# A change to a kernel

A Trainium2 kernel in Tile. Each change is traced through the code before it is run; then its result is given, and at the end why.

## The inputs

From the reference program:

~~~python
D_MODEL = 2048
BATCH = 1
SEQ = 2048
DEPTH = 1
DEC_BATCH = 8
DEC_SEQ = 8
PAST_LEN = 16384
PAGE_SIZE = 128
D_MIX = D_MODEL
LRU_WIDTH = D_MIX // 2
LRU_HEADS = 8
LRU_HEAD_DIM = LRU_WIDTH // LRU_HEADS
LRU_C = 8.0
CONV_WIDTH = 4
SGU_WIDTH = D_MIX - LRU_WIDTH
SGU_HEADS = 8
SGU_HEAD_DIM = SGU_WIDTH // SGU_HEADS
CHUNK = 128
PROJ_WIDTH = 2 * LRU_WIDTH + 3 * SGU_WIDTH
EPS = 1e-6
kernel_name = "hymba_rglru_chunk_sgu_decode_step"
_drawn_inputs = setup_inputs
def setup_inputs(seed: int = 0) -> dict:
    key = jax.random.key(seed)
    ks = jax.random.split(key, 20)
    f32 = jnp.float32
    a_c = jax.random.uniform(ks[9], (DEPTH, LRU_WIDTH), f32, 0.9, 0.999)
    a = a_c ** (1.0 / LRU_C)
    lam = jnp.log(a) - jnp.log1p(-a)
    return {
        "x_prompt": jax.random.normal(ks[0], (BATCH, SEQ, D_MODEL), f32),
        "x_sample": jax.random.normal(ks[1], (DEC_BATCH, DEC_SEQ, D_MODEL), f32),
        "state_rglru_conv": jax.random.normal(ks[2], (DEPTH, DEC_BATCH, CONV_WIDTH - 1, LRU_WIDTH), f32),
        "state_rglru_h": 0.5 * jax.random.normal(ks[3], (DEPTH, DEC_BATCH, LRU_WIDTH), f32),
        "pre_norm_g": 1.0 + 0.02 * jax.random.normal(ks[4], (DEPTH, D_MODEL), f32),
        "post_norm_g": 1.0 + 0.02 * jax.random.normal(ks[5], (DEPTH, D_MODEL), f32),
        "w_in": jax.random.normal(ks[6], (DEPTH, D_MODEL, PROJ_WIDTH), f32) * D_MODEL ** -0.5,
        "conv_w": jax.random.normal(ks[7], (DEPTH, CONV_WIDTH, LRU_WIDTH), f32) * CONV_WIDTH ** -0.5,
        "conv_b": 0.01 * jax.random.normal(ks[8], (DEPTH, LRU_WIDTH), f32),
        "w_rgate": jax.random.normal(ks[10], (DEPTH, LRU_HEADS, LRU_HEAD_DIM, LRU_HEAD_DIM), f32) * LRU_HEAD_DIM ** -0.5,
        "b_rgate": 0.01 * jax.random.normal(ks[11], (DEPTH, LRU_HEADS, LRU_HEAD_DIM), f32),
        "w_igate": jax.random.normal(ks[12], (DEPTH, LRU_HEADS, LRU_HEAD_DIM, LRU_HEAD_DIM), f32) * LRU_HEAD_DIM ** -0.5,
        "b_igate": 0.01 * jax.random.normal(ks[13], (DEPTH, LRU_HEADS, LRU_HEAD_DIM), f32),
        "lru_lambda": lam,
        "sgu_norm_g": 1.0 + 0.02 * jax.random.normal(ks[14], (DEPTH, SGU_WIDTH), f32),
        "w_spatial": jax.random.normal(ks[15], (DEPTH, SGU_HEADS, CHUNK, CHUNK), f32) * CHUNK ** -0.5,
        "b_spatial": 1.0 + 0.02 * jax.random.normal(ks[16], (DEPTH, SGU_HEADS, CHUNK), f32),
        "w_out": jax.random.normal(ks[17], (DEPTH, D_MIX, D_MODEL), f32) * D_MIX ** -0.5,
    }
def setup_inputs(seed=0):
    import zlib
    import numpy as np
    out = dict(_drawn_inputs(seed))
    spreads = {}
    factors = {'post_norm_g': 10.944,
     'b_rgate': 22.653,
     'b_igate': 8.0,
     'sgu_norm_g': 8.181,
     'b_spatial': 14.913}
    for name, (base, spread) in spreads.items():
        noise = np.random.default_rng([zlib.crc32(name.encode()), seed]).standard_normal(out[name].shape)
        drawn = base * np.exp(spread * noise) if base else spread * noise
        out[name] = __import__('jax').numpy.asarray(drawn.astype(out[name].dtype))
    for name, factor in factors.items():
        out[name] = (out[name] * factor).astype(out[name].dtype)
    return out
~~~

## The kernel

This version passes the check below. Parts that the changes do not touch are left out, as marked.

~~~python
from collections import defaultdict
from contextlib import ExitStack
import concourse.bass as bass
import concourse.tile as tile
from concourse import mybir
from concourse.masks import make_identity
from concourse._compat import with_exitstack
F32 = mybir.dt.float32
F32R = mybir.dt.float32r
AF = mybir.ActivationFunctionType
ALU = mybir.AluOpType
AX = mybir.AxisListType
P = 128
D = 2048
KT = D // P
NH = 8
EPS = 1e-6
PROMPT = 2048
NS = 8
LS = 8
SAMP = NS * LS
TP = 512
TH = TP // 2
NG = PROMPT // TP
# ... lines 25 to 27 left out
HALF = KT // 2
Q = 512
W = 1024
DW = 516
CUTS = [slice(0, 256), slice(256, 512), slice(512, 1024)]
HOIST = 50
SPREAD = (2, 5, 8, 11)
LOOK = 3
# ... lines 36 to 43 stand in the diff
    PSUM = bass.MemoryType.PSUM
    cp = ctx.enter_context(tc.tile_pool(name="cp", bufs=1))
    wp = ctx.enter_context(tc.tile_pool(name="wp", bufs=3))
    mp = ctx.enter_context(tc.tile_pool(name="mp", bufs=2))
    dp = ctx.enter_context(tc.tile_pool(name="dp", bufs=13))
    hp = ctx.enter_context(tc.tile_pool(name="hp", bufs=1, space=bass.MemoryType.DRAM))
    ps_g = ctx.enter_context(tc.tile_pool(name="ps_g", bufs=6, space=PSUM))
    ps_a = ctx.enter_context(tc.tile_pool(name="ps_a", bufs=2, space=PSUM))
    first = ExitStack()
    zp = first.enter_context(tc.tile_pool(name="zp", bufs=KT))
    gp = first.enter_context(tc.tile_pool(name="gp", bufs=1))
    bp = first.enter_context(tc.tile_pool(name="bp", bufs=14))
    def blk(name, dt=F32):
        return bp.tile([P, T0 + 3], dt, tag="blk", name=name)
    def dbl(name, dt=F32):
        return dp.tile([P, 2, DW], dt, tag="dbl", name=name)
# ... lines 60 to 72 left out
    side = nc.gpsimd
    def load_consts():
# ... lines 75 to 86 left out
        later(nc.gpsimd.dma_start(bsb, bass.AP(tensor=b.tensor, offset=b.offset, ap=[[0, P], [P, NH], [1, P]])))
# ... lines 88 to 92 left out
    def decay_rate():
        lam = cv[:, C_LAM:C_LAM + NH]
        t = [gp.tile([P, NH], F32, name=f"lm{i}") for i in range(5)]
        later(nc.vector.tensor_scalar(t[0], lam, -1.0, 0.0, op0=ALU.mult, op1=ALU.max))
        later(nc.scalar.activation(t[1], lam, AF.Abs))
        nc.scalar.activation(t[1], t[1], AF.Exp, scale=-1.0)
        nc.vector.tensor_scalar(t[2], t[1], 2.0, None, op0=ALU.add)
# ... lines 100 to 102 left out
        nc.vector.tensor_scalar(t[4], t[3], 1.0 / 21.0, None, op0=ALU.mult)
        for n in range(19, 1, -2):
            nc.vector.scalar_tensor_tensor(t[4], t[4], 1.0 / n, t[3], op0=ALU.add, op1=ALU.mult)
        nc.vector.scalar_tensor_tensor(t[4], t[4], 1.0, t[2], op0=ALU.add, op1=ALU.mult)
        nc.vector.scalar_tensor_tensor(t[4], t[4], 2.0, t[0], op0=ALU.mult, op1=ALU.add)
        pos = cp.tile([P, NH], F32, name="rate_p")
        neg = cp.tile([P, NH], F32, name="rate_n")
        nc.vector.tensor_scalar(pos, t[4], 8.0, None, op0=ALU.mult)
        nc.vector.tensor_scalar(neg, t[4], -8.0, None, op0=ALU.mult)
# ... lines 112 to 116 left out
    state = {}
    def rsqrt_small(ss, n, out, name):
        w = ss.shape[-1]
        s = mp.tile([P, 2, 8], F32, tag="rsm", name=f"rsm{name}")
        m, q = s[:ss.shape[0], 0, :w], s[:ss.shape[0], 1, :w]
        nc.vector.tensor_scalar(m, ss, 1.0 / n, EPS, op0=ALU.mult, op1=ALU.add)
# ... lines 123 to 126 left out
        nc.vector.tensor_scalar(q, q, -0.5, 1.5, op0=ALU.mult, op1=ALU.add)
        nc.vector.tensor_mul(out, out, q)
    def split(src, hi, lo, scale=None):
        if scale is None:
            nc.scalar.activation(hi, src, AF.Copy)
            nc.vector.tensor_sub(lo, src, hi.bitcast(F32))
        else:
            nc.scalar.activation(hi, src, AF.Copy, scale=scale)
            nc.vector.scalar_tensor_tensor(lo, src, scale, hi.bitcast(F32), op0=ALU.mult, op1=ALU.subtract)
    queue = []
    done = {"load": 0, "hi": 0, "lo": 0}
    def cuts_of(n):
        return CUTS if n < 2 else [slice(0, W)]
    def load_one(n):
        key, src = queue[n]
        src = src()
        raw = wp.tile([P, W], F32, tag="wraw", name="wraw" + "_".join(str(x) for x in key))
        for sl in cuts_of(n):
            nc.sync.dma_start(raw[:, sl], src[:, sl])
        state["raw", key] = raw
    def hi_one(n):
        key = queue[n][0]
        raw = state["raw", key]
        h = wp.tile([P, W], F32R, tag="wh", name="wh" + "_".join(str(x) for x in key))
        for sl in cuts_of(n):
            nc.scalar.activation(h[:, sl], raw[:, sl], AF.Copy)
        state["wh", key] = h
    def lo_one(n):
        key = queue[n][0]
        raw, h = state.pop(("raw", key)), state.pop(("wh", key))
        l = wp.tile([P, W], F32R, tag="wl", name="wl" + "_".join(str(x) for x in key))
        for sl in cuts_of(n):
            nc.vector.tensor_sub(l[:, sl], raw[:, sl], h[:, sl].bitcast(F32))
# ... lines 160 to 177 left out
    def quadrants(unit):
        kind, j, u = unit
        if kind == "c":
            return {"B11": cm_src("w_in", j, 0), "B21": cm_src("w_in", j, 1),
                    "B12": cm_src("w_in", j + 1, 0), "B22": cm_src("w_in", j + 1, 1)}
        return {"B11": tm_src(kind, 2 * j, u), "B21": tm_src(kind, 2 * j, 4 + u),
                "B12": tm_src(kind, 2 * j + 1, u), "B22": tm_src(kind, 2 * j + 1, 4 + u)}
    sums = {}
    def make_sums(unit):
# ... lines 187 to 189 left out
        for b in ("B11", "B12", "B22", "B21"):
            t[b] = flat(dbl(f"p{b}{nm}"), W)
            side.dma_start(t[b], src[b])
        def put(k, x):
            sums[unit, k] = hp.tile([P, W], F32, name=f"{k}_{nm}")
            side.dma_start(sums[unit, k], x)
        nc.vector.tensor_add(t["B11"], t["B11"], t["B12"])
        put("P1", t["B11"])
        nc.vector.tensor_add(t["B12"], t["B12"], t["B22"])
        put("P3", t["B12"])
        nc.vector.tensor_add(t["B22"], t["B22"], t["B11"])
        put("P2", t["B22"])
        nc.vector.tensor_add(t["B21"], t["B21"], t["B22"])
        put("P4", t["B21"])
# ... lines 204 to 207 left out
    def row_rstd(acc, name):
        st = mp.tile([P, 5], F32, tag="rsS", name=f"rsS{name}")
        rt = mp.tile([P, 5], F32, tag="rsT", name=f"rsT{name}")
        rb = (mp if name[0] == "o" else gp).tile([P, T0], F32, tag=f"rsB{name}", name=f"rsB{name}", bufs=1)
# ... lines 212 to 216 left out
        with tc.high_priority(offset=HOIST):
# ... lines 218 to 220 left out
        with tc.high_priority(offset=HOIST):
            nc.vector.memset(st[:, 4:5], 0.0)
        with tc.high_priority(offset=HOIST):
            nc.vector.tensor_mul(dg[:SAMP, TP:T0], p2[:SAMP, :SAMP], ident[:SAMP, :SAMP])
        with tc.high_priority(offset=HOIST):
            nc.vector.reduce_sum(st[:, :4], d4, axis=AX.X)
        with tc.high_priority(offset=HOIST):
            nc.vector.reduce_sum(st[:SAMP, 4:5], dg[:SAMP, TP:T0], axis=AX.X)
        with tc.high_priority(offset=HOIST):
# ... lines 230 to 235 left out
        with tc.high_priority(offset=HOIST):
# ... lines 237 to 239 left out
        with tc.high_priority(offset=HOIST):
            nc.vector.tensor_copy(rb[:, :TP], p)
        with tc.high_priority(offset=HOIST):
# ... lines 243 to 245 left out
        with tc.high_priority(offset=HOIST):
# ... lines 247 to 250 left out
    def add_squares(key, k, src, name, dve=False):
# ... lines 252 to 283 left out
    def is_v(job):
        return job[0] == "v"
# ... lines 286 to 294 left out
        job, i = piece
# ... lines 296 to 303 left out
        job, i = piece
# ... lines 305 to 334 left out
    def on_xr(job):
        _, h = job
        xr = blk(f"xr0_{h}")
# ... lines 338 to 351 left out
    def gate_weights(g, hp_):
# ... lines 353 to 356 left out
    def gate_weights_split(g, hp_):
# ... lines 358 to 388 left out
        state[kind, h] = s
    def lru0(hs):
        t = T0
        R, I, A, C, X = {}, {}, {}, {}, {}
# ... lines 393 to 405 left out
        for h in hs:
# ... lines 407 to 411 left out
            tmp = mp.tile([P, NS], F32, tag="ah", name=f"ah{h}")
# ... lines 413 to 422 left out
            nc.vector.tensor_mul(X[h], X[h], state.pop(("gr", h))[:, :t])
# ... lines 424 to 426 left out
    def on_v0(job):
        _, b = job
# ... lines 429 to 432 left out
        for c, p in enumerate(banks(job)):
# ... lines 434 to 437 left out
            nc.scalar.activation(v[:n, :Q], p[:n], AF.Gelu_apprx_tanh, scale=state["rxT"][:n, c:c + 1])
            state["vn", c, b] = v
        for c in range(NC0):
            n = min(P, T0 - c * P)
            s = blk(f"vq0_{c}_{b}")
            nc.scalar.activation(s[:n, :Q], state["vn", c, b][:n, :Q], AF.Square, accum_out=ss[:n, c, b:b + 1])
    def norm_v0():
        ss = state["vss"]
        sv = mp.tile([P, 5], F32, tag="vsv", name="vsv0")
        rv = mp.tile([P, 5], F32, tag="vrv", name="vrv0")
        nc.vector.tensor_add(sv, ss[:, :, 0], ss[:, :, 1])
        rsqrt_small(sv, NH * P, rv, "v0")
        for c in range(NC0):
            n = min(P, T0 - c * P)
            for b in range(2):
                v = state["vn", c, b]
                nc.vector.tensor_scalar(v[:n, :Q], v[:n, :Q], rv[:n, c:c + 1], None, op0=ALU.mult)
        gs = a["sgu_g"]
        for b in range(2):
            gb = blk(f"gb{b}")[:SAMP, :Q]
            nc.gpsimd.dma_start(gb, bass.AP(tensor=gs.tensor, offset=gs.offset + b * Q, ap=[[0, SAMP], [1, Q]]))
            nc.vector.tensor_mul(gb, gb, state["vn", 4, b][:SAMP, :Q])
            nc.gpsimd.dma_start(a["o_v"][:, b * Q:(b + 1) * Q], gb)
    def on_u0(job):
        _, j = job
# ... lines 463 to 465 left out
        nc.scalar.activation(u[:, :T0], u[:, :T0], AF.Gelu_apprx_tanh)
        nc.gpsimd.tensor_mul(u[:, :T0], u[:, :T0], state.pop(("gs", h))[:, :T0])
# ... lines 468 to 475 left out
    def spatial_dve(h, p, s):
        b = bsb[:, h:h + 1, :].to_broadcast([P, TP // P, P])
        nc.vector.scalar_tensor_tensor(s.rearrange("p (c t) -> p c t", t=P),
                                       p.rearrange("p (c t) -> p c t", t=P), col(C_SG, h), b,
                                       op0=ALU.mult, op1=ALU.add)
    def spatial0(h):
# ... lines 482 to 489 left out
        nc.vector.scalar_tensor_tensor(s[:, TP:t].rearrange("p (s l) -> p s l", s=NS),
                                       p2[:, :SAMP].rearrange("p (s l) -> p s l", s=NS),
                                       col(C_SG, h), b2, op0=ALU.mult, op1=ALU.add)
        u = state.pop(("u", h))
        nc.vector.tensor_mul(u[:, :t], u[:, :t], s[:, :t])
        if h < 6:
            sp = hp.tile([P, T0], F32, name=f"cat0_{NH + h}")
            side.dma_start(sp, u[:, :t])
# ... lines 498 to 500 left out
    def on_out0(job):
        _, j = job
        o = blk(f"o0_{j}") if j < 11 else flat(dbl(f"o0_{j}"), T0)
        for p, of, n in cm_banks(job):
# ... lines 505 to 507 left out
        side.dma_start(sp, o[:, :T0])
        state["o0", j] = sp
    def finish0_load(j):
        o = state["fin", j] = flat(dbl(f"fo0_{j}"), T0)
        side.dma_start(o, state.pop(("o0", j)))
    def finish0_scale(j):
        o = state["fin", j]
        nc.vector.scalar_tensor_tensor(o, o, col(C_POST, j), state["roB"], op0=ALU.mult, op1=ALU.mult)
    def finish0_add(j):
        side.dma_start(state["fin", j], a["x0"][j], accum_op=ALU.add)
    def finish0_store(j):
        side.dma_start(a["y0"][j], state.pop(("fin", j)))
    def stat_load(g, n):
        c, b = divmod(n, 2)
        x = flat(dbl(f"xs{g}_{c}_{b}"), W)
        side.dma_start(x, a[f"xt{g}"][c * P:(c + 1) * P, b * W:(b + 1) * W])
        state["xs", g, n] = x
    def stat_sum(g, n):
        c, b = divmod(n, 2)
        if n == 0:
            state["xss", g] = mp.tile([P, 4, 2], F32, tag="xss", name=f"xss{g}")
        x = state.pop(("xs", g, n))
        nc.scalar.activation(x, x, AF.Square, accum_out=state["xss", g][:, c, b:b + 1])
    def stat_rstd(g):
        sv = mp.tile([P, 4], F32, tag="xsv", name=f"xsv{g}")
        rt = mp.tile([P, 4], F32, tag="xrt", name=f"xrt{g}")
        nc.vector.reduce_sum(sv, state["xss", g], axis=AX.X)
        rsqrt_small(sv, D, rt, f"x{g}")
        state["xd", g] = d = dbl(f"xd{g}")
# ... lines 537 to 545 left out
    def z_raw(g, j):
        x = dbl(f"xr{g}_{j}")
        side.dma_start(x[:, :, :TP], a[f"x{g}"][2 * j:2 * j + 2].rearrange("k p t -> p k t"))
        state["R", g, j] = x
    def z_norm(g, j, rows=(0, 1)):
        x = state["R", g, j]
        for i in rows:
            nc.vector.scalar_tensor_tensor(x[:, i, :TP], x[:, i, :TP], col(C_PRE, 2 * j + i), state["rB", g],
                                           op0=ALU.mult, op1=ALU.mult)
    def parts(key, j):
        lo, hi = state[(*key, j)], state.get((*key, 4 + j))
        q = {"A11": lo[:, :, :TH], "A21": lo[:, :, TH:TP]}
        if hi is not None:
            q["A12"], q["A22"] = hi[:, :, :TH], hi[:, :, TH:TP]
        return q
    PLACE = {"A11": "A11", "A22": "A22", "E": "A22", "A12": "A12", "D3": "A21", "D1": "A11", "F": "A12"}
    def pre(key, c, j):
        q = parts(key, j)
        if c == "D3":
            nc.vector.tensor_sub(q["A21"], q["A11"], q["A21"])
        elif c == "E":
            nc.vector.tensor_add(q["A22"], q["A21"], q["A22"])
        elif c == "D1":
            nc.vector.tensor_sub(q["A11"], q["A11"], q["A22"])
        elif c == "F":
            nc.vector.tensor_sub(q["A12"], q["A12"], q["A22"])
    def z_hi(key, c, j):
        nm = "".join(str(x) for x in key)
        t = (zhi if c in ("A11", "A22") else zlo).tile([P, 2, 2, TH], F32R, tag=f"z{c}", name=f"{nm}{c}_{j}")
        nc.scalar.activation(t[:, 0], parts(key, j)[PLACE[c]], AF.Copy)
# ... lines 576 to 579 left out
    def mm_quad(unit_pair, r, p, bk):
        h, l = state["w", unit_pair]
        out = bk[:, p * TH:(p + 1) * TH]
        cont = PROD[r] in ("B21", "B22")
        for kk in range(HALF):
            t = state["Z", ACTS[r], kk // 2]
            zh, zl = t[:, 0, kk % 2], t[:, 1, kk % 2]
            wh, wl = h[:, kk * P:(kk + 1) * P], l[:, kk * P:(kk + 1) * P]
            for n_pass, (w, zz) in enumerate(((wh, zh), (wh, zl), (wl, zh))):
                nc.tensor.matmul(out, w, zz, start=(not cont and p == 0 and kk == 0 and n_pass == 0),
                                 stop=(kk == HALF - 1 and n_pass == 2), skip_group_check=True)
    def mm_wide(key, r, u, bks):
        h, l = state["w", key]
        cont = PROD[r] in ("B21", "B22")
        for kl in range(2):
            kk = 2 * u + kl
            t = state["Z", ACTS[r], kk // 2]
            wh, wl = h[:, kl * Q:(kl + 1) * Q], l[:, kl * Q:(kl + 1) * Q]
            for b in range(2):
                zh, zl = (t[:, i, kk % 2, b * P:(b + 1) * P] for i in range(2))
                for n_pass, (zz, w) in enumerate(((zh, wh), (zh, wl), (zl, wh))):
                    nc.tensor.matmul(bks[b], zz, w, start=(not cont and kk == 0 and n_pass == 0),
                                     stop=(kk == HALF - 1 and n_pass == 2), skip_group_check=True)
    BANK = {"B11": "a", "P4": "e", "P2": "b", "B21": "a", "P3": "c", "P1": "d", "B22": "d"}
    def evac(r, bk, tmp, put):
# ... lines 605 to 619 stand in the diff
    early, tasks, late = defaultdict(list), defaultdict(list), defaultdict(list)
    def at2(s, f, *args):
        tasks[s].append((f, *args))
    def quad(g, name, unit_pairs, put):
        bks, tmp = {}, {}
        def mm(r, p, key):
            b = BANK[PROD[r]]
            if p == 0 and b not in bks:
                bks[b] = bank(f"q{g}{name}{b}")
            mm_quad(key, r, p, bks[b])
# ... lines 630 to 636 stand in the diff
                key = (g, *u, k)
                steps2.append((mm, r, p, key))
            early[len(steps2)].append((take_product, r))
    def wide(g, name, kind, q, put):
        bks, tmp = {}, {}
        def mm(r, u, key):
            b = BANK[PROD[r]]
            if u == 0 and b not in bks:
                bks[b] = [bank(f"w{g}{name}{b}{i}") for i in range(2)]
            mm_wide(key, r, u, bks[b])
# ... lines 647 to 656 stand in the diff
            for i in range(2):
                early[len(steps2) + (i if k != "P1" else 0)].append((take_product, r, i))
    def take(dst, ps, other, op, func=None):
        if op is None:
            nc.scalar.activation(dst, ps, func or AF.Copy)
            return
# ... lines 663 to 679 stand in the diff
            state["xc", g, hp_] = dbl(f"xc{g}_{hp_}")
        xr, xc = state["xr", g, hp_][:, i], state["xc", g, hp_][:, i]
        nc.scalar.activation(xc[:, :TP], xr[:, :TP], AF.Identity, bias=col(C_CB, hp_ + i), scale=col(C_CW, hp_ + i))
    def conv_tap(g, hp_, i, k):
        xr, xc = state["xr", g, hp_][:, i], state["xc", g, hp_][:, i]
        nc.vector.scalar_tensor_tensor(xc[:, :TP], xr[:, k:k + TP], col(C_CW + 8 * k, hp_ + i), xc[:, :TP],
                                       op0=ALU.mult, op1=ALU.add)
        if i == 1 and k == 3:
            nc.vector.tensor_copy(ccar[:, hp_:hp_ + 2, :], state.pop(("xr", g, hp_))[:, :, TP:TP + 3])
# ... lines 689 to 691 left out
    def gate_hi(g, hp_):
        xh = dbl(f"xch{g}_{hp_}", F32R)
        nc.scalar.activation(xh[:, :, :TP], state["xc", g, hp_][:, :, :TP], AF.Copy)
        state["xh", g, hp_] = xh
    def gate_lo(g, hp_):
        xl = dbl(f"xcl{g}_{hp_}", F32R)
# ... lines 698 to 700 left out
    def gate_mm(g, hp_, w):
        xh, xl = state["xh", g, hp_], state["xl", g, hp_]
        ws = slice(w * P, (w + 1) * P)
        for i in range(2):
            w2h, w2l = state["gw", hp_ + i]
            state["gp", i] = p = aux(f"g{w}_{g}_{hp_ + i}")
            for n_pass, (ww, xx) in enumerate(((w2h, xh), (w2h, xl), (w2l, xh))):
                nc.tensor.matmul(p, ww[:, ws], xx[:, i, :TP], start=n_pass == 0, stop=n_pass == 2)
    def gate_sig(g, hp_, w):
        nm, b = (("r", C_BR), ("i", C_BI))[w]
        t = state[nm, g, hp_] = dbl(f"{nm}{g}_{hp_}")
        for i in range(2):
            nc.scalar.activation(t[:, i, :TP], state.pop(("gp", i)), AF.Sigmoid, bias=col(b, hp_ + i))
    def lru_tanh(g, hp_):
        R, t = state["r", g, hp_], dbl(f"t{g}_{hp_}")
# ... lines 716 to 722 left out
    def lru_sq(g, hp_):
        q = state["q", g, hp_] = dbl(f"q{g}_{hp_}")
        nc.scalar.activation(q[:, :, :TP], state["r", g, hp_][:, :, :TP], AF.Square)
    def lru_mult(g, hp_):
        t = state["t", g, hp_][:, :, :TP]
        nc.vector.scalar_tensor_tensor(t, state.pop(("q", g, hp_))[:, :, :TP], 1.0, t, op0=ALU.add, op1=ALU.mult)
    def mul(dst, src):
        d = state[dst][:, :, :TP]
        nc.vector.tensor_mul(d, d, state[src][:, :, :TP])
    def lru_scan(g, hp_, i):
        h = hp_ + i
        X = state["xc", g, hp_]
        nc.vector.tensor_tensor_scan(X[:, i, :TP], state["r", g, hp_][:, i, :TP], state["i", g, hp_][:, i, :TP],
                                     hcar[:, h:h + 1], op0=ALU.mult, op1=ALU.add)
        nc.vector.tensor_copy(hcar[:, h:h + 1], X[:, i, TP - 1:TP])
    def lru_end(g, hp_):
        mul(("xc", g, hp_), ("gr", g, hp_))
# ... lines 740 to 746 stand in the diff
                if (half, 0) not in fresh:
# ... lines 748 to 757 stand in the diff
        return put
    def norm_v(g):
        sv = mp.tile([P, 4], F32, tag="vsv", name=f"vsv{g}")
        rv = state["rv", g] = mp.tile([P, 4], F32, tag="vrv", name=f"vrv{g}")
        nc.vector.reduce_sum(sv, state["vss", g], axis=AX.X)
        rsqrt_small(sv, NH * P, rv, f"v{g}")
    def scale_v(g, b):
        for c in range(4):
# ... lines 766 to 779 stand in the diff
    def spatial_take(g, hp_, i):
        if i == 0:
            state["s", g, hp_] = dbl(f"s{g}_{hp_}")
        spatial_dve(hp_ + i, state["sp"], state["s", g, hp_][:, i, :TP])
    def end_u(g, hp_):
        mul(("u", g, hp_), ("gs", g, hp_))
# ... lines 786 to 792 stand in the diff
                if half not in fresh:
# ... lines 794 to 807 stand in the diff
                state["osp", g, half, qq] = sp
        return put
    def out_rstd(g):
        sv = mp.tile([P, 4], F32, tag="osv", name=f"osv{g}")
# ... lines 812 to 834 stand in the diff
    def finish_store(g, half, qq):
        side.dma_start(rows("y", g, half, qq), state.pop(("fin", g, half, qq))[:, :, :Q])
    def last_finish(g, c, qq):
# ... lines 838 to 844 stand in the diff
    for hp_ in range(0, NH, 2):
        jobs += [("xr", hp_), ("xr", hp_ + 1), ("gr", NH + hp_), ("gr", NH + hp_ + 1)]
    jobs += [("v", 0), ("v", 1)]
    for h in range(0, NH, 2):
        jobs += [("gs", 4 * NH + h), ("gs", 4 * NH + h + 1), ("u", 2 * NH + h), ("u", 2 * NH + h + 1)]
    jobs += [("out", j) for j in range(KT)]
    steps = []
    for job in jobs:
        kind, j = job
        pcs = [(job, i) for i in range(KT // 2 if is_v(job) else 2)]
        if job == ("xr", 0):
            other = ("xr", 1)
            steps += [[pcs[0], (other, 0)], [pcs[1]], [(other, 1)]]
        elif job == ("xr", 1):
            continue
        else:
            steps += [[p] for p in pcs]
    for s in steps:
        for job, i in s:
            kind, j = job
            if is_v(job):
# ... lines 866 to 868 left out
            queue.append(((0, *job, i), src))
    XG = [[("c", h, 0), ("c", NH + h, 0)] for h in range(0, NH, 2)]
    UG = [[("c", 2 * NH + h, 0), ("c", 4 * NH + h, 0)] for h in range(0, NH, 2)]
    for g in range(1, NG):
        def add_quad(us):
            for k in PROD:
                for u in us:
                    queue.append(((g, *u, k), prod_src(u, k)))
        def add_wide(kind, q):
            for k in PROD:
                for u in range(4):
                    queue.append(((g, kind, q, u, k), prod_src((kind, q, u), k)))
# ... lines 881 to 887 left out
    pos_of = {key: n for n, (key, _) in enumerate(queue)}
    handlers = {"xr": on_xr, "gr": on_silu, "gs": on_silu, "v": on_v0, "u": on_u0, "out": on_out0}
    mid = {}
    plan = {job: [(handlers[job[0]], job)] for job in jobs}
    def at(job, f, *args):
        plan[job].append((f, *args))
    f0, f1, f2 = jobs[:3]
    plan[f0], plan[f1] = [], []
    plan[f2] = [(norm_a, "x")]
    mid[jobs[3]] = [(norm_b, "x")] + [(handlers[f[0]], f) for f in (f0, f1, f2)] + [(gate_in0, 0), (gate_in0, 1)]
    for hp_ in range(0, NH, 2):
        i = jobs.index(("gr", NH + hp_ + 1))
        if hp_ == 0:
            i += 1
        else:
            at(jobs[i - 1], gate_in0, hp_)
            at(jobs[i - 1], gate_in0, hp_ + 1)
        plan[jobs[i]] = [(gate_mm0, hp_), (gate_mm0, hp_ + 1)] + plan[jobs[i]]
        at(jobs[i + 1], lru0, (hp_, hp_ + 1))
    at(("v", 1), norm_v0)
    for h in range(NH - 2):
        at(("gs", 4 * NH + h + 2), spatial0, h)
# ... lines 910 to 922 stand in the diff
    z_load(0)
    make_identity(nc, ident)
    nc.vector.memset(ones, 1.0)
    warm = cp.tile([P, 1], F32, name="warm")
    nc.scalar.activation(warm, ones[:, :1], AF.Copy)
    prep_to(1)
    for k in range(KT):
        for n in (1, 2) if k == 0 else range(k + 2, min(k + 3, KT)):
            z_load(n)
        z_do(k)
        for n, kk in ((2, 0), (3, 5), (4, 9)):
            if k == kk:
# ... lines 935 to 941 stand in the diff
        for job, i in step:
            if i == 0:
                for f, *args in mid.get(job, []):
                    f(*args)
            if i == (KT // 2 - 1 if is_v(job) else 1):
                for f, *args in plan[job]:
                    f(*args)
    nc.gpsimd.dma_start(a["o_cs"], ncs)
    nc.gpsimd.dma_start(a["o_hs"], nhs)
    first.close()
    zlo = ctx.enter_context(tc.tile_pool(name="zlo", bufs=4, reuse_waits="tile"))
    zhi = ctx.enter_context(tc.tile_pool(name="zhi", bufs=4, reuse_waits="tile"))
    for c in ACTS:
        for j in range(4):
            if c == "E":
                pre(("R", 1), "D3", j)
            if c in ("E", "D1", "F"):
                pre(("R", 1), c, j)
            z_hi(("R", 1), c, j)
            z_lo(("R", 1), c, j)
    def combine(key, c, j, s):
        at2(s, z_hi, key, c, j)
        at2(s + 1, z_lo, key, c, j)
    for g in range(1, NG):
        G = len(steps2)
        V, U, O, R2 = G + 56, G + 84, G + 140, G + 168
# ... lines 968 to 975 stand in the diff
                at2(e + 1 + m // 2, conv_tap, *k, m // 3, 1 + m % 3)
            at2(e + 4, gate_hi, *k)
            at2(e + 5, gate_lo, *k)
            at2(e + 6, act, ("gr", *k), AF.Silu)
            late[e + 6].append((gate_mm, *k, 0))
            at2(e + 7, gate_sig, *k, 0)
            late[e + 8].append((gate_mm, *k, 1))
# ... lines 983 to 985 left out
            for t, (f, *args) in zip(ts, ((mul, ("i", *k), ("xc", *k)), (lru_exp, *k), (lru_sq, *k), (lru_mult, *k),
                                          (act, ("t", *k), AF.Sqrt), (mul, ("i", *k), ("t", *k)),
                                          (lru_scan, *k, 0), (lru_scan, *k, 1), (lru_end, *k))):
                at2(e + t, f, *args)
        wide(g, "v", "w_v", 0, put_v(g))
        if g == 1:
            for j in range(KT):
                t = 4 + 3 * j // 2 if j < 10 else V + 11 + 2 * (j - 10)
                at2(t, finish0_load, j)
                t = max(t + 3, 9)
                at2(t, finish0_scale, j)
# ... lines 997 to 1008 stand in the diff
        for n, us in enumerate(UG):
            quad(g, f"ug{n}", us, put_ug(g, 2 * n))
            e, k = len(steps2), (g, 2 * n)
            for i in range(2):
                late[e - 10 + 2 * i].append((spatial_prod, *k, i))
                at2(e - 9 + 2 * i, spatial_take, *k, i)
            at2(e + 1, act, ("u", *k), AF.Gelu_apprx_tanh)
            at2(e + 2, mul, ("u", *k), ("s", *k))
            at2(e + 3, act, ("gs", *k), AF.Silu)
            at2(e + 4, end_u, *k)
# ... lines 1019 to 1040 stand in the diff
        if g + 1 < NG:
            for n in range(8):
                at2(O + 2 + 3 * n // 2, stat_load, g + 1, n)
                at2(O + 5 + 3 * n // 2, stat_sum, g + 1, n)
            at2(O + 18, stat_rstd, g + 1)
            late[O + 19].append((stat_spread, g + 1))
            at2(O + 20, stat_take, g + 1)
            for j in range(8):
                at2(O + 18 + j, z_raw, g + 1, j)
                for i in range(2):
                    at2(O + 22 + 2 * j + i, z_norm, g + 1, j, (i,))
            key = ("R", g + 1)
            for j in range(4):
# ... lines 1054 to 1066 stand in the diff
    base = pos_of[steps2[0][3]]
    with tc.manual_schedule():
        for s in range(len(steps2) + 4):
            upto("load", base + s + LOADS)
            upto("hi", base + s + LOOK)
            for f, *args in early[s] + tasks[s]:
                f(*args)
            upto("lo", base + s + LOOK)
            if s < len(steps2):
                f, *args = steps2[s]
                f(*args)
            for f, *args in late[s]:
# ... lines 1079 to 1085 stand in the diff
    nc.gpsimd.dma_start(a["o_hp"], hcar)
def _layout(inp):
    import numpy as np
    f = {k: np.asarray(v) for k, v in inp.items()}
    xs = f["x_sample"].reshape(SAMP, D)
    xpr = f["x_prompt"][0]
    ins = {}
    for g in range(NG):
# ... lines 1094 to 1104 left out
    def wrow(w):
        n = w.shape[1] // Q
        return np.ascontiguousarray(w.reshape(KT // 2, 2, P, n, Q).transpose(3, 0, 2, 1, 4))
# ... lines 1108 to 1124 left out
def kernel(**inputs):
# ... lines 1126 to 1133 left out
    outs = {f"y{g}": (TP, D) if g else (KT, P, T0) for g in range(NG)}
    outs.update(o_cp=(P, NH, 3), o_hp=(P, NH), o_cs=(P, NH, NS, 3), o_hs=(P, NH, NS), o_v=(SAMP, NH * P))
# ... lines 1136 to 1140 left out
    y0 = r["y0"].reshape(D, T0).T
    yp = np.concatenate([y0[:TP]] + [r[f"y{g}"] for g in range(1, NG)], axis=0)[None]
    ysm = y0[TP:].reshape(NS, LS, D)
# ... lines 1144 to 1149 left out
~~~

## The check

Each version is built for the chip and then run in the instruction-level simulator with its race detector on. The run must end, and the outputs must be finite and agree with the reference within bounds. A version can fail by a data race, a semaphore race, a deadlock, NaN or inf, wrong values, a read of memory that it has not written, or a refusal by the build. The simulator fills memory that was never written with NaN and refuses most reads of bytes that still belong to an earlier tile. Tile gives a tile its slot at its first write; tiles of one tag take their slots in the order in which the code first writes them, while other ready work may be reordered; a deadlock over slots is found when the kernel is built.

## Change 1, to the kernel above

~~~diff
--- before.py
+++ after.py
@@ -36,8 +36,8 @@
 LOADS = 6
 C_PRE, C_POST, C_CW, C_CB, C_BR, C_BI, C_LAM, C_SG = 0, 16, 32, 64, 72, 80, 88, 96
 C_N = 104
-PROD = ["B11", "P4", "P2", "B21", "P3", "P1", "B22"]
-ACTS = ["A11", "A22", "E", "A12", "D3", "D1", "F"]
+PROD = ["B11", "P4", "B21", "P2", "P1", "P3", "B22"]
+ACTS = ["A11", "A22", "A12", "E", "D1", "D3", "F"]
 @with_exitstack
 def hybrid_layer(ctx: ExitStack, tc: tile.TileContext, a):
     nc = tc.nc
@@ -605,15 +605,16 @@
         k = PROD[r]
         if k == "B11":
             nc.scalar.activation(tmp["U"], bk["a"], AF.Copy)
+        elif k == "B21":
+            put(0, 0, bk["a"], None, None)
         elif k == "P2":
             nc.vector.tensor_sub(tmp["U"], bk["b"], tmp["U"])
-        elif k == "B21":
-            put(0, 0, bk["a"], None, None)
+        elif k == "P1":
+            nc.scalar.activation(tmp["D"], bk["d"], AF.Copy)
         elif k == "P3":
-            nc.vector.tensor_sub(tmp["W"], tmp["U"], bk["c"])
-            put(0, 1, bk["e"], tmp["W"], ALU.subtract)
-        elif k == "P1":
-            put(1, 1, bk["d"], tmp["W"], ALU.add)
+            w = put(0, 1, tmp["U"], bk["c"], ALU.subtract, False)
+            put(1, 1, w, tmp["D"], ALU.add)
+            put(0, 1, bk["e"], w, ALU.subtract)
         elif k == "B22":
             put(1, 0, bk["d"], tmp["U"], ALU.add)
     steps2 = []
@@ -630,7 +631,7 @@
         def take_product(r):
             if r == 0:
                 t = dbl(f"uw{g}{name}")
-                tmp.update(U=t[:, 0, :TP], W=t[:, 1, :TP])
+                tmp.update(U=t[:, 0, :TP], D=t[:, 1, :TP])
             evac(r, bks, tmp, put)
         for r, k in enumerate(PROD):
             for p, u in enumerate(unit_pairs):
@@ -647,10 +648,10 @@
         def take_product(r, i):
             if i == 0 and r == 0:
                 tmp["U"] = dbl(f"U{g}{name}")
-            elif i == 0 and PROD[r] == "P3":
-                tmp["W"] = dbl(f"W{g}{name}")
+            elif i == 0 and PROD[r] == "P1":
+                tmp["D"] = dbl(f"D{g}{name}")
             evac(r, {x: y[i] for x, y in bks.items()}, {x: y[:, i, :TP] for x, y in tmp.items()},
-                 lambda n, half, ps, other, op: put(n, half, i, ps, other, op, tmp))
+                 lambda n, half, *args: put(n, half, i, tmp, *args))
         for r, k in enumerate(PROD):
             for u in range(4):
                 steps2.append((mm, r, u, (g, kind, q, u, k)))
@@ -663,17 +664,21 @@
         nc.vector.tensor_tensor(dst, ps, other, op=op)
         if func is not None:
             nc.scalar.activation(dst, dst, func)
+    def two(x):
+        return x if isinstance(x, list) or x is None else [x[:, :TH], x[:, TH:]]
+    def take_two(dst, ps, other, op):
+        for i in range(2):
+            take(dst[i], two(ps)[i], None if other is None else two(other)[i], op)
+        return dst
     def put_xg(g, hp_):
-        def put(n, half, ps, other, op):
+        def put(n, half, ps, other, op, last=True):
             if n == 0 and half == 0:
                 xr = state["xr", g, hp_] = dbl(f"xr{g}_{hp_}")
                 state["gr", g, hp_] = dbl(f"gr{g}_{hp_}")
                 nc.vector.tensor_copy(xr[:, :, :3], ccar[:, hp_:hp_ + 2, :])
             xr, gr = state["xr", g, hp_], state["gr", g, hp_]
             sl = slice(half * TH, (half + 1) * TH)
-            o = (lambda i: None) if other is None else (lambda i: other[:, i * TH:(i + 1) * TH])
-            take(xr[:, n, 3 + half * TH:3 + (half + 1) * TH], ps[:, :TH], o(0), op)
-            take(gr[:, n, sl], ps[:, TH:], o(1), op)
+            return take_two([xr[:, n, 3 + half * TH:3 + (half + 1) * TH], gr[:, n, sl]], ps, other, op)
         return put
     def conv_first(g, hp_, i):
         if i == 0:
@@ -740,7 +745,7 @@
         state["C", g, hp_ // 2] = state["xc", g, hp_]
     def put_v(g):
         fresh = {}
-        def put(n, half, i, ps, other, op, tmp):
+        def put(n, half, i, tmp, ps, other, op, last=True):
             if ("vss", g) not in state:
                 state["vss", g] = mp.tile([P, 4, 2], F32, tag="vss", name=f"vss{g}")
             if n == 0:
@@ -748,10 +753,12 @@
                     fresh[half, 0] = dbl(f"vn{g}_{half}")
                 t = fresh[half, 0]
             else:
-                t = tmp["U" if half == 0 else "W"]
+                t = tmp["U" if half == 0 else "D"]
             c = 2 * half + i
             v = t[:, i, :Q]
-            take(v, ps, other, op, AF.Gelu_apprx_tanh)
+            take(v, ps, other, op, AF.Gelu_apprx_tanh if last else None)
+            if not last:
+                return v
             state["vn", c, n] = v
             s = mp.tile([P, Q], F32, tag="junk", name=f"vq{g}_{c}_{n}", bufs=1)
             nc.scalar.activation(s, v, AF.Square, accum_out=state["vss", g][:, c, n:n + 1])
@@ -766,14 +773,12 @@
             v = state["vn", c, b]
             nc.vector.tensor_scalar(v, v, state["rv", g][:, c:c + 1], None, op0=ALU.mult)
     def put_ug(g, hp_):
-        def put(n, half, ps, other, op):
+        def put(n, half, ps, other, op, last=True):
             if n == 0 and half == 0:
                 state["u", g, hp_], state["gs", g, hp_] = dbl(f"u{g}_{hp_}"), dbl(f"gs{g}_{hp_}")
             u, gs = state["u", g, hp_], state["gs", g, hp_]
             sl = slice(half * TH, (half + 1) * TH)
-            o = (lambda i: None) if other is None else (lambda i: other[:, i * TH:(i + 1) * TH])
-            take(u[:, n, sl], ps[:, :TH], o(0), op)
-            take(gs[:, n, sl], ps[:, TH:], o(1), op)
+            return take_two([u[:, n, sl], gs[:, n, sl]], ps, other, op)
         return put
     def spatial_prod(g, hp_, i):
         state["sp"] = spatial_pe(hp_ + i, str(g))
@@ -786,7 +791,7 @@
         state["C", g, 4 + hp_ // 2] = state["u", g, hp_]
     def put_o(g, q):
         fresh = {}
-        def put(n, half, i, ps, other, op, tmp):
+        def put(n, half, i, tmp, ps, other, op, last=True):
             if ("oss", g) not in state:
                 state["oss", g] = mp.tile([P, 4, 4], F32, tag="oss", name=f"oss{g}")
             if n == 0:
@@ -794,14 +799,18 @@
                     fresh[half] = dbl(f"o{g}_{q}_{half}")
                 t = fresh[half]
             else:
-                t = tmp["U" if half == 0 else "W"]
+                t = tmp["U" if half == 0 else "D"]
             c, qq = 2 * half + i, 2 * q + n
             o = t[:, i, :Q]
             take(o, ps, other, op)
+            if not last:
+                return o
             s = mp.tile([P, Q], F32, tag="junk", name=f"oq{g}_{c}_{qq}", bufs=1)
             nc.scalar.activation(s, o, AF.Square, accum_out=state["oss", g][:, c, qq:qq + 1])
             if g == NG - 1:
                 state["o", g, c, qq] = o
+            elif q == 1:
+                state["fin", g, half, qq] = t
             elif i == 1:
                 sp = hp.tile([P, 2, Q], F32, name=f"o{g}_{qq}_{half}")
                 side.dma_start(sp, t[:, :, :Q])
@@ -812,23 +821,23 @@
         state["ors", g] = mp.tile([P, 4], F32, tag="ors", name=f"ors{g}")
         nc.vector.reduce_sum(sv, state["oss", g], axis=AX.X)
         rsqrt_small(sv, D, state["ors", g], f"o{g}")
-    def load_gq(g, qq):
-        gq = mp.tile([P, Q], F32, tag="gq", name=f"gq{g}_{qq}", bufs=1)
+    def load_gq(g, q):
+        gq = state["gq", q] = dbl(f"gq{g}_{q}")
         pg = a["post_g"]
-        side.dma_start(gq, bass.AP(tensor=pg.tensor, offset=pg.offset + qq * Q, ap=[[0, P], [1, Q]]))
-        state["gq"] = gq
+        nc.sync.dma_start(gq[:, :, :Q], bass.AP(tensor=pg.tensor, offset=pg.offset + 2 * q * Q,
+                                                ap=[[0, P], [Q, 2], [1, Q]]))
+    def gq(qq):
+        return state["gq", qq // 2][:, qq % 2, :Q]
     def rows(name, g, half, qq):
         return a[f"{name}{g}"][half * TH:(half + 1) * TH, qq * Q:(qq + 1) * Q].rearrange("(b p) c -> p b c", p=P)
     def finish_load(g, half, qq):
-        if half == 0:
-            load_gq(g, qq)
         o = state["fin", g, half, qq] = dbl(f"fo{g}_{half}_{qq}")
         side.dma_start(o[:, :, :Q], state.pop(("osp", g, half, qq)))
     def finish_scale(g, half, qq):
         o = state["fin", g, half, qq]
         for i in range(2):
             c = 2 * half + i
-            nc.vector.scalar_tensor_tensor(o[:, i, :Q], o[:, i, :Q], state["ors", g][:, c:c + 1], state["gq"],
+            nc.vector.scalar_tensor_tensor(o[:, i, :Q], o[:, i, :Q], state["ors", g][:, c:c + 1], gq(qq),
                                            op0=ALU.mult, op1=ALU.mult)
     def finish_add(g, half, qq):
         side.dma_start(state["fin", g, half, qq][:, :, :Q], rows("xt", g, half, qq), accum_op=ALU.add)
@@ -838,7 +847,7 @@
         o = state["o", g, c, qq]
         x = dbl(f"lx{g}_{c}_{qq}")[:, 0, :Q]
         nc.sync.dma_start(x, a[f"xt{g}"][c * P:(c + 1) * P, qq * Q:(qq + 1) * Q])
-        nc.vector.scalar_tensor_tensor(o, o, state["ors", g][:, c:c + 1], state["gq"], op0=ALU.mult, op1=ALU.mult)
+        nc.vector.scalar_tensor_tensor(o, o, state["ors", g][:, c:c + 1], gq(qq), op0=ALU.mult, op1=ALU.mult)
         nc.vector.tensor_add(x, x, o)
         nc.sync.dma_start(a[f"y{g}"][c * P:(c + 1) * P, qq * Q:(qq + 1) * Q], x)
     jobs = []
@@ -910,13 +919,19 @@
     end = ("u", 3 * NH - 1)
     plan[end] = ([(cz_do, range(8))] + plan[end]
                  + [(spatial0, NH - 2), (cz_do, range(8, 14)), (spatial0, NH - 1), (cz_do, range(14, 16))])
+    by_step = defaultdict(list)
+    clock, when = 0.0, []
+    for s in steps:
+        when.append(clock)
+        clock += sum(6.8 if is_v(job) else 6.3 for job, _ in s)
     for n, u in enumerate(units):
-        at(jobs[5 + (4 * n) // 3], make_sums, u)
+        t = 60 + 20.5 * n
+        by_step[next(i for i, x in enumerate(when) if x >= t)].append((make_sums, u))
     for n in range(8):
         at(("out", 8 + n // 4), stat_load, 1, n)
-        at(("out", 8 + n // 4), stat_sum, 1, n)
+        at(("out", 9 + n // 4), stat_sum, 1, n)
     for f in (stat_rstd, stat_spread, stat_take):
-        at(("out", 10), f, 1)
+        at(("out", 11), f, 1)
     for j in range(8):
         at(("out", 10 + j // 2), z_raw, 1, j)
         at(("out", 12 + j // 3), z_norm, 1, j)
@@ -935,7 +950,9 @@
                 prep_to(n)
     pos, neg = decay_rate()
     wst, wss, bsb, st_c, st_h = load_consts()
-    for step in steps:
+    for n, step in enumerate(steps):
+        for f, *args in by_step[n]:
+            f(*args)
         job, i = step[0]
         prep_to(pos_of[(0, *job, i)] + LOOK)
         gemm(step)
@@ -968,8 +985,8 @@
         for n, us in enumerate(XG):
             quad(g, f"xg{n}", us, put_xg(g, 2 * n))
             e, k = len(steps2), (g, 2 * n)
-            at2(e - 10, gate_weights, *k)
-            at2(e - 5, gate_weights_split, *k)
+            at2(e - 8, gate_weights, *k)
+            at2(e - 3, gate_weights_split, *k)
             at2(e, conv_first, *k, 0)
             at2(e + 1, conv_first, *k, 1)
             for m in range(6):
@@ -997,12 +1014,19 @@
                 at2(t + 1, finish0_add, j)
                 at2(t + 4, finish0_store, j)
         else:
-            for n in range(8):
-                t, k = G + 3 + 3 * n // 2, (g - 1, n % 2, n // 2)
-                at2(t, finish_load, *k)
-                at2(t + 3, finish_scale, *k)
-                at2(t + 4, finish_add, *k)
-                at2(t + 7, finish_store, *k)
+            at2(G - 1, load_gq, g - 1, 1)
+            for n in range(4):
+                k = (g - 1, (1, 1, 0, 0)[n], (3, 2, 2, 3)[n])
+                at2(G + 4 + n, finish_scale, *k)
+                at2(G + 5 + n, finish_add, *k)
+                at2(G + 10 + n, finish_store, *k)
+            at2(G + 8, load_gq, g - 1, 0)
+            for n in range(4):
+                k = (g - 1, n % 2, n // 2)
+                at2(G + 5 + n, finish_load, *k)
+                at2(G + 11 + n, finish_scale, *k)
+                at2(G + 12 + n, finish_add, *k)
+                at2(G + 17 + n, finish_store, *k)
         at2(U + 2, norm_v, g)
         at2(U + 3, scale_v, g, 0)
         at2(U + 5, scale_v, g, 1)
@@ -1019,22 +1043,17 @@
         B, key = O - 14, ("C", g)
         for j in range(4):
             combine(key, "A11", j, B + 3 + j)
-        for j, s in enumerate((B + 7, B + 7, B + 8, O + 5)):
-            combine(key, "A22", j, s)
-        for j, s in enumerate((B + 9, B + 11, B + 13, O + 2)):
-            at2(s - 1, pre, key, "D3", j)
-        for j, s in enumerate((B + 9, B + 11, B + 13, O + 6)):
+            combine(key, "A22", j, (B + 7, B + 7, B + 8, O + 5)[j])
+            at2((B + 8, B + 10, B + 12, O + 2)[j], pre, key, "D3", j)
+            combine(key, "A12", j, (B + 9, B + 11, B + 12, O + 6)[j])
+            s = (B + 10, B + 13, O + 1, O + 7)[j]
             at2(s, pre, key, "E", j)
             combine(key, "E", j, s + 1)
-        for j, s in enumerate((O + 1, O + 3, O + 5, O + 7)):
-            combine(key, "A12", j, s)
-        for j, s in enumerate((O + 7, O + 8, O + 8, O + 9)):
-            combine(key, "D3", j, s)
-        for j in range(4):
-            at2(O + 9 + j, pre, key, "D1", j)
-            combine(key, "D1", j, O + 10 + j)
-            at2(O + 13 + j, pre, key, "F", j)
-            combine(key, "F", j, O + 14 + j)
+            at2(O + 8 + j, pre, key, "D1", j)
+            combine(key, "D1", j, O + 9 + j)
+            combine(key, "D3", j, O + 13 + j)
+            at2(O + 17 + j, pre, key, "F", j)
+            combine(key, "F", j, O + 18 + j)
         for q in range(2):
             wide(g, f"o{q}", "w_or", q, put_o(g, q))
         at2(len(steps2) + 2, out_rstd, g)
@@ -1054,13 +1073,13 @@
                 combine(key, "A11", j, R2 + 2 + j)
                 combine(key, "A22", j, R2 + 8 + j)
                 at2(R2 + 10 + j, pre, key, "D3", j)
-                at2(R2 + 12 + j, pre, key, "E", j)
-                combine(key, "E", j, R2 + 13 + j)
-                combine(key, "A12", j, R2 + 16 + j)
+                combine(key, "A12", j, R2 + 12 + j)
+                at2(R2 + 14 + j, pre, key, "E", j)
+                combine(key, "E", j, R2 + 16 + j)
                 at2(R2 + 18 + j, pre, key, "D1", j)
-                combine(key, "D3", j, R2 + 19 + j)
-                combine(key, "D1", j, R2 + 22 + j)
-                at2(R2 + 22 + j, pre, key, "F", j)
+                combine(key, "D1", j, R2 + 19 + j)
+                combine(key, "D3", j, R2 + 23 + j)
+                at2(R2 + 21 + j, pre, key, "F", j)
                 combine(key, "F", j, R2 + 26 + j)
     late[4].append((norm_a, "o"))
     late[7].append((norm_b, "o"))
@@ -1079,7 +1098,6 @@
                 f(*args)
     g = NG - 1
     for qq in (0, 1, 2, 3):
-        load_gq(g, qq)
         for c in range(4):
             last_finish(g, c, qq)
     nc.gpsimd.dma_start(a["o_cp"], ccar)
~~~

### Trace

1. The hunks, in diff order.
 - `PROD`/`ACTS`: product order changes, feeding the weight queue, bank order and z order.
 - `evac`: W goes. D holds P1, and w sits in the output tile of (0,1).
 - `quad`/`wide`: second temporary is D (tag "dbl").
 - `take_two`, `put_xg`, `put_v`, `put_ug`, `put_o`: return the destination, new `last` flag. `put_o` keeps q == 1 tiles in "fin".
 - `load_gq`: moves from `mp` to two-row "dbl" tiles, on `nc.sync`.
 - `make_sums`, stat and gate-weight times move.
 - finish schedule: four tiles finished in place, four reloaded.
 - `combine`/`pre` times for "C" and "R".
 - the tail loses `load_gq(g, qq)`.

2. Pairing and algebra. Both lists pair B11/A11, P4/A22, B21/A12, P2/E, P1/D1, P3/D3, B22/F, as before. Old: W = U - c, (0,1) = e - W, (1,1) = d + W. New: w = U - c, then w + D with D = P1, then e - w. The values are equal. For v and o the (1,1) destination is D itself, an exact in-place add that precedes the overwrite of w. With `last=False`, Gelu and Square are skipped.

3. Does B22 overwrite bank d before P1 is copied? In `wide` starting at s, P1 runs s+16..s+19 and both halves are copied at `early[s+20]`; B22 starts at s+24. Bank a: B11 is copied at s+4/s+5 and B21 starts at s+8. B22 uses start=False after P1's start, and P3 writes c, a separate tile, so its clear does not reach d. Each order holds.

4. PSUM slots, 6 in `ps_g`, wide: a, e, b take all six at s+12; a is released at s+12/13; d comes at s+16; b is released at s+16/17; c comes at s+20. Slots come from a free pool, so e staying live until P3 is no obstacle. The peak is six.

5. Z tiles, key "C", B = O-14. The last U quad reads A11 at B..B+1, A22 at B+2..3, A12 at B+4..5, E at B+6..7, D1 at B+8..9, D3 at B+10..11, F at B+12..13. New writes begin at B+3, B+7, B+9, B+11, O+9, O+13, O+18, all later. First reads in o0: A22 j=3 at O+7 (lo at O+6), A12 j=3 at O+11 (lo O+7), E j=3 at O+15 (lo O+9), D1 at O+16, D3 at O+20, F at O+24 (lo O+19). All are ready.

6. In-place sources: A22 j=3 lo at O+6, E `pre` at O+7; D3 `pre` O+2 before that; D1 `pre` at O+8+j after both; F `pre` at O+17+j after A12 lo. For "R": A22 lo R2+9+j, E `pre` R2+14+j, D1 `pre` R2+18+j, F `pre` R2+21+j; Z writes trail reads (E read R2+12+j, written R2+16+j; D3 read R2+20+j, written R2+23+j). No stale value results.

7. `finish_scale` for q=1 at G+4 uses `ors` from `out_rstd` at G+2 and gq from G-1. The last evacuation of o1 is at `early[G+1]`. `finish_load` reads "osp" written for q=0 only, which matches n//2 in {0,1}. Names are all set.

8. Who writes gq for `last_finish`? The removed tail load leaves `state["gq", 1]` from `at2(G - 1, load_gq, g - 1, 1)` and `state["gq", 0]` from `at2(G + 8, ...)`, both of g=3. The values fit, since `post_g` does not depend on g. Their last reader is after the whole schedule, so two of the 13 "dbl" slots stay taken from G+8 of g=3 to the end. Does the rest fit into 11?

9. Count at the first U quad (steps U..U+13), no gq yet.
 - four `xc` tiles kept as `state["C", g, 0..3]`, read by `combine` only from B+3: 4.
 - v tiles: two `fresh` and U and D from `put_v`. `scale_v` scales them in place at U+3 and U+5; no copy is printed, and `spatial_prod` passes only the head and name, so the vn tiles are its source. The body of `spatial_pe` is left out; no other printed name holds v. Head 3's product is `late[U+20]`, head 7's `late[O-8]`: 4.
 - `uw`, from U+2: 1.
 - `s`, by `spatial_take` at e-9 = U+5: 1.
 - u and gs, first written by `put(0, 0, bk["a"], ...)`. B21 is now third, so this is `early[U+6]` (formerly U+8): 2.
 Sum: 12. In g=1 and g=2 the gq tiles are absent or released by G+14, so this fits.

10. The second quad, at U+20 early: 4 xc, u0, 4 vn (head 3's product comes late in that step), uw, s, u1, gs1 = 13. The fourth at B+6: 4 xc, u0..u2, 2 vn, uw, s, u3, gs3 = 13. Both are exactly full in g=1 and g=2.

11. Now g=3. At U+5 the count is 4+4+1+1 plus 2 gq = 12. At U+6 u takes the 13th and gs needs a 14th. Can anything release first? xc waits for `combine` at B+3 and beyond; vn b=0 waits for PE at U+20, vn b=1 for O-8; s waits for `mul` at U+16 with u; uw waits for this quad's P3 and B22 evacuations, which write into gs; gq waits for the tail.

12. Could PE run ahead to U+20 and release vn? The gs write is `nc.scalar.activation` from `take` with op None. These writes stand inside `tc.manual_schedule()`, so the `hi_one` activations written after it cannot pass. `upto("hi", base + s + LOOK)` with LOOK = 3 covers PE only to about U+9. PE needs wh for U+9 and stops short of U+20. The cycle closes: gs waits for vn, xc, uw or gq, and each waits behind that activation.

13. Remaining places. `make_sums` is spread by `by_step` outside the manual schedule; its deadlines cannot be checked, as `units` is left out. The gq source `[[0, P], [Q, 2], [1, Q]]` is in bounds: 2*q*Q + 1023 is at most 2047. `tensor_tensor` with both operands in SBUF is legal, and mixed operands have one in PSUM.

14. Weighing. Arithmetic, bank reuse and z ordering hold. The first fault is slot exhaustion in "dbl" in group 3, where gq tiles kept alive for `last_finish` push a demand of 12 to 14 against `bufs=13`. It does not depend on timing and would be met when the kernel is built. The reservation is the unseen body of `spatial_pe`. The forecast is a deadlock over slots.

Verdict before the run: it deadlocks (chance of passing: 14 in 100).

### Result

The version deadlocked.

~~~text
DeadlockException: Deadlock detected!
Tile gs3_0_22579 (needed by I-22581, InstActivation from kernel.py::662) is waiting for a slot of tag 'dbl' of pool 'dp' (bufs=13); all of that tag's slots are held by D3v_22192, U3v_21836, gq2_0_20036, gq2_1_19721, s3_0_22546, u3_0_22578, uw3ug0_22429, vn3_0_22027, vn3_1_22269, xc3_0_20247, xc3_2_20750, xc3_4_21251, xc3_6_21752.
Tile wraw3_c_16_0_B22_22614 (needed by I-22615, InstDMACopy from kernel.py::145) is waiting for a slot of tag 'wraw' of pool 'wp' (bufs=3); all of that tag's slots are held by wraw3_c_16_0_P3_22538, wraw3_c_32_0_P1_22503, wraw3_c_32_0_P3_22574.
If the tiles on a line above must be live at the same time, raise bufs= for their tag or give some of them another tag.
  line 1156, in kernel: with tile.TileContext(nc) as tc:
~~~

## Trying a fix

Steps 8 and 11 found this: `gq2_0` and `gq2_1` are the two tiles kept for `last_finish`, and `gs3_0` is the 14th claim on 13 slots. The repair is to load `post_g` again after the schedule, so that both are released inside group 3.

~~~diff
--- before.py
+++ after.py
@@ -1098,4 +1098,6 @@
                 f(*args)
     g = NG - 1
+    for q in range(2):
+        load_gq(g, q)
     for qq in (0, 1, 2, 3):
         for c in range(4):
~~~

In group 3 the last readers of the two gq tiles become `finish_scale` at G+7 and G+14, before U. The U quads then peak at 13, as in group 2, which was passed. In the tail eight output tiles and two gq tiles leave three slots for `lx`; during `o0` the count stays near ten. What remains is a fault in values or a race that the deadlock hid. Chance of passing: 85 in 100.

The patched version passed the check.

The run confirms that the repeated loads free the slots group 3 needs, and the counts in the tries hold. It does not prove each hunk alone, and the patched version was not run on a chip. The patch cures the fault. It gives up the part of the change that dropped the tail's loads: `post_g` is loaded again after the schedule, in two tiles of tag "dbl".

## Why change 1 failed

The deciding rule: a tag has a fixed number of slots, and a tile keeps its slot until its last use. Before the change these lines were protected twice: gq had a tag of its own in `mp` with `bufs=1`, so it took nothing from `dbl`, and the tail loaded it anew before `last_finish` read it.

On a chip. The build stops while the instructions are being ordered, so no program exists and nothing reaches a chip.

The trace in hindsight. Steps 8 to 12 decided it: the tiles summed there are the holders in the message. The printed list also settles the doubt that step 9 left about `spatial_pe`: the four v tiles were indeed live.

The counts hold. Step 14's "a demand of 12 to 14 against `bufs=13`" fits the first U quad. Step 10's full sets of 13 plus two gq tiles would make 15 at the second and fourth U quads, but the first quad already fails at 14. Step 13 left the `make_sums` deadlines open because `units` is not printed; the pass of the patched version found no fault in them. No second fault showed.

To carry over. When a buffer moves from a tag of its own into a shared one and a reload before its last readers is dropped, follow the stored handle to those readers. Then recount the live tiles of the tag at its fullest points, in the last loop trip too.
